# A change to a kernel

A Trainium2 kernel in raw Bass. Each change is traced through the code before it is run; then its result is given, and at the end why.

## The inputs

From the reference program:

~~~python
D_MODEL = 1024
BATCH = 1
SEQ = 256
DEPTH = 2
N_META = 16
LEAD = 128
PAD = LEAD - N_META
Q_BLOCK = 128
CHUNK = 64
EPS = 1e-6
NEG_INF = -1e30
MLA_HEADS = 8
MLA_Q_LORA = 256
MLA_KV_LORA = 128
MLA_NOPE = 64
MLA_ROPE = 32
MLA_V = 64
MLA_QK = MLA_NOPE + MLA_ROPE
MLA_VW = MLA_HEADS * MLA_V
ROPE_THETA = 10000.0
GLA_HEADS = 4
GLA_DK = 64
GLA_DV = 128
GLA_KW = GLA_HEADS * GLA_DK
GLA_VW = GLA_HEADS * GLA_DV
GLA_GATE_RANK = 16
GLA_GATE_NORM = 16.0
HGRN_HEADS = 4
HGRN_DK = 128
HGRN_DV = 128
HGRN_KW = HGRN_HEADS * HGRN_DK
HGRN_VW = HGRN_HEADS * HGRN_DV
N_BRANCH = 3
IN_SPLITS = (MLA_Q_LORA, MLA_KV_LORA, MLA_ROPE, GLA_KW, GLA_KW, GLA_VW, GLA_GATE_RANK, GLA_VW, HGRN_KW, HGRN_KW, HGRN_VW, HGRN_VW, N_BRANCH * D_MODEL)
IN_COLS = sum(IN_SPLITS)
D_FF = 2816
N_EXPERTS = 8
TOP_K = 2
D_EXPERT = 3584
MOE_BLOCK = 128
N_DENSE = (DEPTH + 1) // 2
N_MOE = DEPTH // 2
kernel_name = 'hybrid_mla_gla_hgrn2_moe_block'
~~~

The reference program's inputs, by name, type and shape:

~~~text
x: float32 [1, 256, 1024]
meta_tokens: float32 [16, 1024]
attn_norm: float32 [2, 1024]
w_in: float32 [2, 1024, 7088]
mla_cq_norm: float32 [2, 256]
w_mla_uq: float32 [2, 256, 768]
mla_ckv_norm: float32 [2, 128]
w_mla_ukv: float32 [2, 128, 1024]
mla_q_norm: float32 [2, 96]
mla_k_norm: float32 [2, 96]
w_gla_g2: float32 [2, 16, 256]
b_gla_g: float32 [2, 256]
gla_o_norm: float32 [2, 128]
hgrn_lower_bounds: float32 [2, 512]
hgrn_o_norm: float32 [2, 128]
w_mla_o: float32 [2, 512, 1024]
w_gla_o: float32 [2, 512, 1024]
w_hgrn_o: float32 [2, 512, 1024]
w_out: float32 [2, 1024, 1024]
ffn_norm: float32 [2, 1024]
w_ff_gate: float32 [1, 1024, 2816]
w_ff_up: float32 [1, 1024, 2816]
w_ff_down: float32 [1, 2816, 1024]
w_router: float32 [1, 1024, 8]
b_router: float32 [1, 8]
w_exp_gate: float32 [1, 8, 1024, 3584]
w_exp_up: float32 [1, 8, 1024, 3584]
w_exp_down: float32 [1, 8, 3584, 1024]
~~~

## The kernel

This version passes the check below. Parts that the changes do not touch are left out, as marked.

~~~python
from contextlib import ExitStack
import concourse.bass as bass
import numpy as np
from concourse import mybir
F32, F32R, I32 = mybir.dt.float32, mybir.dt.float32r, mybir.dt.int32
ALU = mybir.AluOpType
ACT = mybir.ActivationFunctionType
AX = mybir.AxisListType
P = 128
D = 1024
KD = D // P
META = 16
SEQ = 256
# ... lines 14 to 18 left out
HEADS, NOPE, ROPE, VDIM = 8, 64, 32, 64
QK = NOPE + ROPE
CH = 64
# ... lines 22 to 27 left out
NE = 8
DE = 3584
SWAP = np.roll(np.arange(ROPE), ROPE // 2)
COL = dict(dq=0, dkv=256, kr=384, gq=416, gk=672, gv=928, gd=1440, r=1456,
# ... lines 32 to 44 stand in the diff
    for name, n in (("attn", 8), ("ffn", 8), ("cq", 2), ("ckv", 1), ("qn", 1), ("kn", 1), ("bg", 2),
                    ("glao", 1), ("hgrno", 1), ("lb", 4)):
        PCOL[name] = at
# ... lines 48 to 83 left out
def dense_tile(a, layer, kind, i):
# ... lines 85 to 89 left out
    elif kind in ("fg", "fu"):
# ... lines 91 to 94 left out
    else:
# ... lines 96 to 102 left out
        if kind == "v":
            c0 = COL["gv"] + i * P if i < 4 else COL["hi"] + (i - 4) * P
        elif kind in ("f", "q"):
            c0 = COL["hf" if kind == "f" else "hq"] + i * P
        else:
            c0 = COL[kind] + i * P
# ... lines 109 to 117 left out
def la_steps(layer, unit):
    if unit == 0:
        at = [("gz", 0, 3), ("scan", 0, 5), ("mul1", 0, 10), ("mul2", 0, 12), ("mul3", 0, 14)]
        vt = 20
    else:
        at = [("pre", 0, 5), ("scan", 0, 6), ("mul1", 0, 9), ("mul2", 0, 11), ("mul3", 0, 12)]
        vt = 13
    at += [("vt", c, vt + c) for c in range(3)]
    late = vt + 3 + (unit == 0)
# ... lines 127 to 144 left out
        at = 2 * (g0 + kinds.index(("gd", 0))) + 2
# ... lines 146 to 155 left out
        for unit, first in enumerate((("gd", 0), ("f", 0), ("f", 2))):
# ... lines 157 to 160 left out
    order = [(slot, s) for slot in sorted(side) for s in side[slot]]
    shares = dict(pe={}, act={}, dve={})
    for slot, s in order:
        for engine, late in zip(shares, (0, *LATE.get(s[1], (0, 0)))):
            shares[engine].setdefault(slot + late, []).append(s)
    return jobs, shares
def bass_hybrid_trunk(nc, A, out):
    jobs, shares = build_schedule()
    NG = len(jobs)
    parts, outputs, of_job = 0, 0, []
    nexp, nsilu, ngate = 0, 0, 0
    for layer, kind, i in jobs:
# ... lines 173 to 193 left out
    for e, (engine, have) in enumerate(zip(shares, (PE_PART, ACT_PART, DVE_PART))):
# ... lines 195 to 206 left out
    with ExitStack() as ctx:
        def sb(name, shape, dt=F32, c=ctx):
            return c.enter_context(nc.sbuf_tensor(name, shape, dt))
        def sem(name):
            return ctx.enter_context(nc.semaphore(name))
        bank = [ctx.enter_context(nc.psum_tensor(f"bank{i}", [P, 512], F32)) for i in range(8)]
# ... lines 213 to 215 left out
        C = sb("C", [P, A["consts"].shape[1]])
# ... lines 217 to 226 left out
        at = 0
# ... lines 228 to 230 left out
        ident, ones = C[:, cc["ident"]], C[:, cc["ones"]]
# ... lines 232 to 252 left out
        S = sb("S", [P, 4, 4, P], c=tok)
# ... lines 254 to 280 left out
        HL = sb("HL", [P, NF, T], F32R, dense)
        XH = sb("XH", [P, KD, T], F32R, dense)
# ... lines 283 to 322 stand in the diff
        ones_landed, const_landed, par_landed, small_landed = (
            sem("ones_landed"), sem("const_landed"), sem("par_landed"), sem("small_landed"))
        small_used = sem("small_used")
        zeroed, sq_added = sem("zeroed"), sem("sq_added")
        hi_made, lo_made = sem("hi_made"), sem("lo_made")
        stream_done = sem("stream_done")
        bank_free = [sem("bank0_free"), sem("bank1_free")]
        norm_sq, norm_sum, norm_r, u_ready = sem("norm_sq"), sem("norm_sum"), sem("norm_r"), sem("u_ready")
# ... lines 331 to 340 left out
        mlanded = [sem(f"mlanded{i}") for i in range(MRAW)]
        router_landed = sem("router_landed")
        moe_const, turned_u, turned_h = sem("moe_const"), sem("turned_u"), sem("turned_h")
        u_whole, u_hi = sem("u_whole"), sem("u_hi")
        utok_made, acc_loaded = sem("utok_made"), sem("acc_loaded")
        logits_ready, router_diff, router_exp = sem("logits_ready"), sem("router_diff"), sem("router_exp")
        chosen, ranked, items_ready = sem("chosen"), sem("ranked"), sem("items_ready")
        sel_ready, slots_set, pair_landed = sem("sel_ready"), sem("slots_set"), sem("pair_landed")
        slot_row_made, w_made, slots_filled = sem("slot_row_made"), sem("w_made"), sem("slots_filled")
# ... lines 350 to 360 stand in the diff
                self.eng, self.s, self.n = eng, s, 0
            def __call__(self, ins):
                ins.then_inc(self.s, 1)
                self.n += 1
            def wait(self):
                self.eng.wait_ge(self.s, self.n)
# ... lines 367 to 371 left out
        def expert_chunk(e, k):
            return A["w_exp"][bass.ds(e, 1), k, :, :].rearrange("o p c -> (o p) c")
# ... lines 374 to 379 left out
        for g, (_, kind, i) in enumerate(jobs):
# ... lines 381 to 393 left out
        def _(sp):
# ... lines 395 to 397 left out
            for g, (layer, kind, i) in enumerate(jobs):
# ... lines 399 to 403 left out
                if kind == "gk" and i == 0:
# ... lines 405 to 407 left out
                    sp.dma_start(wuq[:], A["w_uq"][layer]).then_inc(small_landed, 16)
                    sp.dma_start(wukv[:], A["w_ukv"][layer]).then_inc(small_landed, 16)
                    sp.dma_start(wg2[:], A["w_gla_g2"][layer]).then_inc(small_landed, 16)
                if g >= RAW:
                    sp.wait_ge(stream_done, of_job[g - RAW]["part"] + of_job[g - RAW]["parts"])
                src, (r, c) = tile_source(layer, kind, i)
                sp.dma_start(raw[g % RAW][:, 0:r * c].rearrange("p (r c) -> p r c", r=r), src).then_inc(landed[g % RAW], 16)
            last_wo = J(DEPTH - 1, "wo", 3)
# ... lines 416 to 437 stand in the diff
                    sp.wait_ge(chunk_done, i * ITEM + (k - MRAW + 1))
                    load_chunk(e, k)
                e = sp.value_load(it_i[0:1, bass.ds(i + 1, 1)], min_val=0, max_val=NE - 1)
                for k in range(MRAW):
                    sp.wait_ge(chunk_done, i * ITEM + (ITEM + k - MRAW + 1))
                    load_chunk(e, k)
            e = sp.value_load(it_i[0:1, bass.ds(n_before, 1)], min_val=0, max_val=NE - 1)
            for k in range(MRAW, ITEM):
                sp.wait_ge(chunk_done, n_before * ITEM + (k - MRAW + 1))
# ... lines 447 to 455 stand in the diff
                if g in squares_at and squares_at[g][1]:
                    phase, m = squares_at[g]
# ... lines 458 to 460 left out
                    pool.tensor_tensor(gt[:, 0, :], gt[:, 0, :], gt[:, m, :], ALU.add).then_inc(sq_added, 1)
                if kind == "wo" and ORDER[i // 4] == 1:
                    for half in range(2):
# ... lines 464 to 468 left out
                        pool.tensor_tensor(mixed[:, m, c], mixed[:, m, c], gate_of(b, m)[:, c], ALU.add).then_inc(mix_done, 1)
# ... lines 470 to 476 stand in the diff
            pool.wait_ge(slots_set, 16)
            pool.wait_ge(pair_landed, 16)
            pool.wait_ge(slot_row_made, 1)
            pool.wait_ge(w_made, 1)
            for b in range(2):
                for n in range(2):
                    pool.indirect_dma_start(slots, bass.IndirectOffsetOnAxis(slot_row[:, b, n:n + 1], 0),
# ... lines 484 to 522 stand in the diff
            A_ = nc.scalar.activation
# ... lines 524 to 537 left out
            def raw_hi(m):
                drained(act, norm_after[1] + m)
                A_(XH[:, m, :], hT[:, m, :], ACT.Copy,
                   scale=par[:, 0, PCOL["ffn"] + m:PCOL["ffn"] + m + 1]).then_inc(x_hi, 1)
# ... lines 542 to 561 left out
            def evacuate(g):
# ... lines 563 to 568 left out
                ps = bank[o % 2][:, c]
# ... lines 570 to 664 left out
            def la(unit, name, i):
                scale = 1.0 / 16 if unit % 3 == 0 else 1.0
                layer = unit // 3
                L = bank[6 + i % 2]
# ... lines 669 to 698 left out
                elif name == "kt":
# ... lines 700 to 704 left out
                    else:
                        A_(KLT[0:CH, 3, :], L[0:CH, 0:256], ACT.Copy).then_inc(la_act, 1)
                elif name == "o":
                    act.wait_ge(la_psum, N(unit, name, i, "pe"))
                    for n, rows in enumerate((P, P) if asks(layer) else (P, P, META)):
                        st(A_(ob[0:rows, i % 2, n * P:(n + 1) * P], L[0:rows, n * P:(n + 1) * P], ACT.Square,
                              accum_out=rl[0:rows, i % 2, n:n + 1]))
                    st.wait()
# ... lines 713 to 721 stand in the diff
                square(0, m)
# ... lines 723 to 729 left out
            for g in range(NG):
# ... lines 731 to 741 left out
                for half in range(2):
                    if half == 0 and g:
                        mixture_hi(g - 1)
                    if half == 0 and g in squares_at:
# ... lines 746 to 753 stand in the diff
                        if takes(ACT_PART, s):
# ... lines 755 to 757 left out
            for b in range(2):
                st(A_(row_r[:, b:b + 1], bank[2 + b][:, 0:1], ACT.Ln, bias=eps[:, 0:1], scale=1.0 / D))
# ... lines 760 to 770 stand in the diff
                    A_(utok[:, b, half * 512:(half + 1) * 512], bank[6 * b + half][:], ACT.Copy,
                       scale=row_r[:, b:b + 1]).then_inc(utok_made, 1)
            act.wait_ge(router_diff, 1)
            A_(top[:, :, 2], top[:, :, 2], ACT.Exp).then_inc(router_exp, 1)
            for b in range(2):
                for half in range(2):
# ... lines 777 to 810 stand in the diff
            E = nc.vector
            TT, TS, STT, CP = E.tensor_tensor, E.tensor_scalar, E.scalar_tensor_tensor, E.tensor_copy
# ... lines 813 to 844 left out
            def evacuate(g):
# ... lines 846 to 851 left out
                ps = bank[o % 2][:, c]
# ... lines 853 to 1041 left out
            def la(unit, name, i):
                layer, u = divmod(unit, 3)
                L = bank[6 + i % 2]
# ... lines 1045 to 1090 left out
                elif name == "ds":
                    dve.wait_ge(la_psum, N(unit, name, i, "pe"))
                    where = [(2 * i, 0, 64), (2 * i + 1, 64, 128)] if u == 0 else [(i, 0, 128)]
                    for c in range(4):
                        for n, (h, a, b) in enumerate(where):
                            ps = L[a:b, c * P:(c + 1) * P]
# ... lines 1097 to 1163 left out
            st(TT(lbp[:, 0, 0, :], lbt[:, 1, :], lbt[:, 1, :], ALU.subtract))
            st.wait()
# ... lines 1166 to 1183 stand in the diff
                        zero_pads()
                    phase += 1
                for half in range(2):
                    if half == 1:
                        evacuate(g)
                    elif g:
                        finish(g - 1)
# ... lines 1191 to 1198 stand in the diff
            dve.wait_ge(logits_ready, 1)
            R = lambda n: rt[:, n, :, :]
            lg, e1, s1, lg2, e2, s2, cs, gs, tmp = (R(n) for n in range(9))
# ... lines 1202 to 1218 left out
            TT(cs, s1, s2, ALU.add).then_inc(chosen, 1)
            TT(top[:, :, 2], top[:, :, 1], top[:, :, 0], ALU.subtract).then_inc(router_diff, 1)
            nb, end, start = (R(9 + n)[:, 0, :] for n in range(3))
            at = rt[:, 0:2, :, :]
            st(E.memset(start[:, 0:1], 0.0))
            dve.wait_ge(ranked, 1)
# ... lines 1225 to 1235 stand in the diff
            st.wait()
            st(E.tensor_reduce(slot[:].rearrange("p b n -> p n b"), at, AX.X, ALU.add))
# ... lines 1238 to 1240 left out
            for b in range(2):
                ins = TS(sel[:, b, :], iota, slot_min[:, b:b + 1], None, ALU.is_equal)
                if b == 0:
# ... lines 1244 to 1255 stand in the diff
            st(TT(ended, MC[0:1, 0:16].rearrange("p (n o) -> p n o", o=1).broadcast_to([1, 16, NE]),
                  end[0:1, :].rearrange("p (o e) -> p o e", o=1).broadcast_to([1, 16, NE]), ALU.is_ge))
# ... lines 1258 to 1260 left out
            TS(it_i[:], item_f[:], float(NE - 1), None, ALU.min).then_inc(items_ready, 1)
            st(CP(nit_i[:, 0:1], end[0:1, NE - 1:NE]))
            TS(nit_i[:, 1:2], end[0:1, NE - 1:NE], 1.0, None, ALU.subtract).then_inc(items_ready, 1)
            dve.wait_ge(router_exp, 1)
# ... lines 1265 to 1305 stand in the diff
            def norm(phase):
                for k in range(1, KD, 2) if phase == 0 else (KD - 2, KD - 1):
# ... lines 1308 to 1323 left out
            def stream(g, half):
# ... lines 1325 to 1346 left out
                first = kind != "fd" or i % 3 == 0
# ... lines 1348 to 1434 left out
            def la(unit, name, i):
                layer, u = divmod(unit, 3)
                L = bank[6 + i % 2]
# ... lines 1438 to 1582 left out
            def gather():
                for half in range(2):
# ... lines 1585 to 1653 stand in the diff
def constants():
    c = {n: np.zeros((P, w), np.float32) for n, w in CONSTS}
# ... lines 1656 to 1658 left out
    half = ROPE // 2
# ... lines 1660 to 1663 left out
    for c0, q0, n in ((0, META + P, T), (T, META, META + P), (T + META + P, 0, META)):
# ... lines 1665 to 1671 left out
    moe = np.concatenate([np.tile(np.arange(P)[None, :], (P, 1)), p[:, None] < p[None, :],
                          np.zeros((P, P))], 1).astype(np.float32)
    moe[:, 2 * P] = -1
# ... lines 1675 to 1685 stand in the diff
    ins["tokens"] = np.ascontiguousarray(tokens.T.reshape(KD, P, T).transpose(1, 0, 2))
    par = np.zeros((P, DEPTH, NPAR), np.float32)
    src = dict(attn="attn_norm", ffn="ffn_norm", cq="mla_cq_norm", ckv="mla_ckv_norm", qn="mla_q_norm",
               kn="mla_k_norm", bg="b_gla_g", glao="gla_o_norm", hgrno="hgrn_o_norm", lb="hgrn_lower_bounds")
    for name, key in src.items():
        v = np.asarray(a[key])
        for layer in range(DEPTH):
            rows = min(P, v.shape[1])
# ... lines 1694 to 1705 left out
    for g, (layer, kind, i) in enumerate(jobs):
        tile = dense_tile(a, layer, kind, i)
        ins["w_dense"][g, :, 0:tile.shape[1]] = tile
# ... lines 1709 to 1719 stand in the diff
    from concourse.bass_utils import run_bass_kernel_spmd as _run
    nc = _bacc.Bacc("TRN2", target_bir_lowering=False, num_devices=1)
    arrays = {f"in_{n}": a for n, a in lay_out(inputs).items()}
    A = {n[3:]: nc.dram_tensor(n, a.shape, mybir.dt.from_np(a.dtype), kind="ExternalInput").ap()
# ... lines 1724 to 1727 left out
~~~

## The check

Each version is built for the chip and then run in the instruction-level simulator with its race detector on. The run must end, and the outputs must be finite and agree with the reference within bounds. A version can fail by a data race, a semaphore race, a deadlock, NaN or inf, wrong values, a read of memory that it has not written, or a refusal by the build. The simulator fills memory that was never written with NaN and refuses most reads of bytes that still belong to an earlier tile.

## Change 1, to the kernel above

~~~diff
--- before.py
+++ after.py
@@ -32,13 +32,35 @@
            hq=1968, hf=2480, hi=2992, hg=3504, gate=4016)
 BLOCKS = ((0, META), (META, P), (META + P, P))
 RAW, HI, LOOK, LOOK_LO = 6, 4, 3, 2
-MRAW, MHI, MLOOK = 7, 6, 4
-EC = 512
-N_BL = DE // EC
-GU = 4 * N_BL
+MRAW = 14
+ROWS = 32
+N_T = 3
+CAP = ROWS * N_T
+NQ = P // ROWS
+MAX_ITEMS = 13
+PAIR_W = 2 + 2 * NQ
+DQ = D // NQ
+STRIPS = ((0, 1024), (1024, 1024), (2048, 1024), (3072, 512))
 N_DN = DE // P // 2
+def expert_order():
+    order, ends = [], []
+    for s, (c0, w) in enumerate(STRIPS):
+        n = 2048 // w
+        for which in range(2):
+            order += [(s, which, kt, n) for kt in range(0, KD, n)]
+            ends.append(len(order) - 1)
+    return order, ends[0::2], ends[1::2]
+GATE_UP, GATE_END, UP_END = expert_order()
+GU = len(GATE_UP)
 ITEM = GU + N_DN
-GATHER_AT = 34
+TURN_AT = 34
+def turned_at(s, t, h, q):
+    return STRIPS[s][0] * N_T // NQ + (t * (STRIPS[s][1] // (NQ * P)) + h) * P + q * ROWS
+def h_block(f):
+    s = min(f // 8, 3)
+    n = STRIPS[s][1] // (NQ * P)
+    q, h = divmod(f - 8 * s, n)
+    return s, h, q
 PCOL = {}
 def param_columns():
     at = 0
@@ -283,40 +305,36 @@
         XL = sb("XL", [P, KD, T], F32R, dense)
         dense.close()
         mix.close()
-        mhi_last = sb("mhi_last", [P, 2048], F32R)
-        hh = sb("hh", [P, DE // P, P], F32R)
-        hl = sb("hl", [P, DE // P, P], F32R)
-        xh = sb("xh", [P, KD, P], F32R)
-        xl = sb("xl", [P, KD, P], F32R)
+        turned_hs = sb("turned_hs", [P, DE * CAP // P])
+        xt = sb("xt", [P, KD, CAP])
         utok = sb("utok", [P, 2, D])
         acc = sb("acc", [P, 2, D])
-        sg = sb("sg", [P, EC])
-        hs = sb("hs", [P, EC])
-        ysb = sb("ysb", [P, D])
+        sg = sb("sg", [P, N_T * DQ])
+        hs = sb("hs", [P, N_T * DQ])
+        ysb = sb("ysb", [P, N_T, DQ])
+        y_last = sb("y_last", [P, N_T, DQ])
         xtok = sb("xtok", [P, D])
-        mlanding = ExitStack()
-        mraw = [sb(f"mraw{i}", [P, 2048], c=mlanding) for i in range(MRAW)]
-        mlanding.close()
-        mlo = [sb(f"mlo{i}", [P, 2048], F32R) for i in range(MRAW)]
-        mhi = [sb(f"mhi{i}", [P, 2048], F32R) for i in range(MHI - 1)] + [mhi_last]
         sel = sb("sel", [P, 2, P])
-        MC = sb("MC", [P, P * 3])
-        iota, tri, least = MC[:, 0:P], MC[:, P:2 * P], MC[:, 2 * P:2 * P + NE]
         rt = sb("rt", [P, 14, 2, NE])
         slot, top = sb("slot", [P, 2, 2]), sb("top", [P, 2, 4])
         row_r, slot_min = sb("row_r", [P, 2]), sb("slot_min", [P, 2])
-        pair = sb("pair", [P, 2, 2, 2])
         slot_row = sb("slot_row", [P, 2, 2], I32)
         iit = sb("iit", [1, 16 * NE])
         item_f = sb("item_f", [1, 16])
         it_i = sb("it_i", [1, 16], I32)
         nit_i = sb("nit_i", [1, 2], I32)
-        next_pair, this_pair = sb("next_pair", [P, 2]), sb("this_pair", [P, 2])
+        next_pair, this_pair = sb("next_pair", [P, 2]), sb("this_pair", [P, N_T, 2])
+        late = sb("late", [P, 4976])
+        chunk = [sb(f"chunk{i}", [P, 2048]) for i in range(MRAW)]
+        MC = sb("MC", [P, P * 3])
+        pair = sb("pair", [P, 2, 2, PAIR_W])
+        iota, tri, least = MC[:, 0:P], MC[:, P:2 * P], MC[:, 2 * P:2 * P + NE]
         next_row, this_row = next_pair[:].bitcast(I32), this_pair[:].bitcast(I32)
-        this_w = this_pair[:, 1:2]
-        slots = nc.dram_tensor("slots", (13 * P, 2), F32, kind="Internal").ap()
+        slots = nc.dram_tensor("slots", ((MAX_ITEMS + 1) * CAP, PAIR_W), F32, kind="Internal").ap()
         u_rows = nc.dram_tensor("u_rows", (3 * P, D), F32, kind="Internal").ap()
-        y_rows = nc.dram_tensor("y_rows", (3 * P, D), F32, kind="Internal").ap()
+        ysum = acc[:].rearrange("p b d -> p (b d)")[:, 0:N_T * DQ].rearrange("p (t c) -> p t c", t=N_T)
+        y_rows = nc.dram_tensor("y_rows", (3 * P * NQ, DQ), F32, kind="Internal").ap()
+        y_whole = y_rows.rearrange("(r q) c -> r (q c)", q=NQ)
         landed = [sem(f"landed{i}") for i in range(RAW)]
         x_landed = [sem(f"x_landed{i}") for i in range(KD // 2)]
         zero_made, pair_added = sem("zero_made"), sem("pair_added")
@@ -350,11 +368,10 @@
         pairs_loaded, this_made, rows_landed = sem("pairs_loaded"), sem("this_made"), sem("rows_landed")
         u_stored, h_stored, y_added, rows_added = sem("u_stored"), sem("h_stored"), sem("y_added"), sem("rows_added")
         row_step = sem("row_step")
-        x_gathered, xh_made, xl_made = sem("x_gathered"), sem("xh_made"), sem("xl_made")
-        mhi_made, mlo_made, chunk_done = sem("mhi_made"), sem("mlo_made"), sem("chunk_done")
-        sg_made, h_made, h_turned, hh_made, hl_made = (
-            sem("sg_made"), sem("h_made"), sem("h_turned"), sem("hh_made"), sem("hl_made"))
-        y_half_made = sem("y_half_made")
+        x_gathered, x_front, x_back = sem("x_gathered"), sem("x_front"), sem("x_back")
+        chunk_done, sg_made, h_made, h_turned = sem("chunk_done"), sem("sg_made"), sem("h_made"), sem("h_turned")
+        front_kept, back_kept, y_made = sem("front_kept"), sem("back_kept"), sem("y_made")
+        y_gathered = sem("y_gathered")
         out_stored, rows_stored, last_made = sem("out_stored"), sem("rows_stored"), sem("last_made")
         class Steps:
             def __init__(self, eng, s):
@@ -416,22 +433,22 @@
             sp.wait_ge(stream_done, last_wo["part"] + last_wo["parts"])
             sp.wait_ge(mix_done, 16 * DEPTH)
             sp.dma_start(MC[:], A["moe_consts"]).then_inc(moe_const, 16)
+            sp.dma_start(pair[:].rearrange("p b n t -> p (b n t)"), A["pair_rows"]).then_inc(pair_landed, 16)
             def load_chunk(e, k):
-                sp.dma_start(mraw[k % MRAW][:], expert_chunk(e, k)).then_inc(mlanded[k % MRAW], 16)
+                sp.dma_start(chunk[k % MRAW][:], expert_chunk(e, k)).then_inc(mlanded[k % MRAW], 16)
             for k in range(MRAW):
                 load_chunk(0, k)
-            sp.dma_start(slots, A["slot_rows"]).then_inc(slots_set, 16)
-            sp.dma_start(pair[:].rearrange("p b n t -> p (b n t)"), A["pair_rows"]).then_inc(pair_landed, 16)
+            sp.dma_start(slots.rearrange("(p r) t -> p (r t)", p=ROWS), A["slot_rows"]).then_inc(slots_set, 16)
             sp.wait_ge(zeroed, 2)
             sp.dma_start(u_rows[SEQ:SEQ + P, :], xtok[:]).then_inc(u_stored, 16)
-            sp.dma_start(y_rows[SEQ:SEQ + P, :], xtok[:]).then_inc(h_stored, 16)
+            sp.dma_start(y_whole[SEQ:SEQ + P, :], xtok[:]).then_inc(h_stored, 16)
             sp.wait_ge(utok_made, 4)
             sp.dma_start(u_rows[0:SEQ, :].rearrange("(b p) d -> p b d", p=P), utok[:]).then_inc(u_stored, 16)
             sp.wait_ge(acc_loaded, 4)
-            sp.dma_start(y_rows[0:SEQ, :].rearrange("(b p) d -> p b d", p=P), acc[:]).then_inc(h_stored, 16)
+            sp.dma_start(y_whole[0:SEQ, :].rearrange("(b p) d -> p b d", p=P), acc[:]).then_inc(h_stored, 16)
             sp.wait_ge(items_ready, 2)
-            n_items = sp.value_load(nit_i[0:1, 0:1], min_val=1, max_val=12)
-            n_before = sp.value_load(nit_i[0:1, 1:2], min_val=0, max_val=11)
+            n_items = sp.value_load(nit_i[0:1, 0:1], min_val=1, max_val=MAX_ITEMS)
+            n_before = sp.value_load(nit_i[0:1, 1:2], min_val=0, max_val=MAX_ITEMS - 1)
             with nc.Fori(0, n_before, engines=bass.OrderedEngineSet([sp.engine]), hint_back_edge=True) as i:
                 e = sp.value_load(it_i[0:1, bass.ds(i, 1)], min_val=0, max_val=NE - 1)
                 for k in range(MRAW, ITEM):
@@ -447,9 +464,9 @@
                 load_chunk(e, k)
             sp.wait_ge(rows_added, n_before + 1)
             sp.dma_start(out[0].rearrange("(p r) d -> p (r d)", p=P),
-                         y_rows[0:SEQ, :].rearrange("(p r) d -> p (r d)", p=P)).then_inc(out_stored, 16)
+                         y_whole[0:SEQ, :].rearrange("(p r) d -> p (r d)", p=P)).then_inc(out_stored, 16)
             sp.wait_ge(out_stored, 16)
-            sp.wait_ge(rows_stored, 16)
+            sp.wait_ge(rows_stored, 16 * N_T)
         @block.gpsimd
         def _(pool):
             for g, (layer, kind, i) in enumerate(jobs):
@@ -470,7 +487,7 @@
             pool.wait_ge(norm_r, len(norm_before) + 2)
             pool.memset(xtok[:], 0.0).then_inc(zeroed, 1)
             pool.wait_ge(items_ready, 2)
-            n_before = pool.value_load(nit_i[0:1, 1:2], min_val=0, max_val=11)
+            n_before = pool.value_load(nit_i[0:1, 1:2], min_val=0, max_val=MAX_ITEMS - 1)
             pool.wait_ge(u_stored, 32)
             pool.wait_ge(h_stored, 32)
             pool.sem_inc(rows_added, 1)
@@ -484,39 +501,40 @@
                                             pair[:, b, n, :], None).then_inc(slots_filled, 16)
             pool.wait_ge(slots_filled, 64)
             def load_pairs(i):
-                pool.dma_start(this_pair[:], slots[bass.ds(i * P, P), :]).then_inc(pairs_loaded, 16)
-                pool.dma_start(next_pair[:], slots[bass.ds(i * P + P, P), :]).then_inc(pairs_loaded, 16)
-                pool.wait_ge(pairs_loaded, i * 32 + 32)
+                for q in range(NQ):
+                    pool.dma_start(this_pair[q * ROWS:(q + 1) * ROWS, :, :],
+                                   slots[bass.ds(i * CAP, CAP), 2 + 2 * q:4 + 2 * q].rearrange(
+                                       "(t p) c -> p t c", p=ROWS)).then_inc(pairs_loaded, 16)
+                pool.dma_start(next_pair[0:CAP, :], slots[bass.ds(i * CAP + CAP, CAP), 0:2]).then_inc(pairs_loaded, 16)
+                pool.wait_ge(pairs_loaded, i * (16 * (NQ + 1)) + 16 * (NQ + 1))
                 pool.sem_inc(this_made, 1)
             def next_rows(i):
                 load_pairs(i)
                 pool.wait_ge(x_gathered, i * 2 + 2)
                 pool.sem_inc(row_step, 1)
-                pool.indirect_dma_start(xtok[:], None, u_rows[:],
-                                        bass.IndirectOffsetOnAxis(next_row[:, 0:1], 0)).then_inc(rows_landed, 16)
+                pool.indirect_dma_start(xtok[0:CAP, :], None, u_rows[:],
+                                        bass.IndirectOffsetOnAxis(next_row[0:CAP, 0:1], 0)).then_inc(rows_landed, 16)
             def add_rows(i):
-                pool.wait_ge(y_half_made, i * 2 + 4)
-                pool.sem_inc(row_step, 1)
-                pool.indirect_dma_start(y_rows[:], bass.IndirectOffsetOnAxis(this_row[:, 0:1], 0), ysb[:], None,
-                                        compute_op=ALU.add).then_inc(y_added, 16)
-                pool.wait_ge(y_added, i * 16 + 16)
+                for t in range(N_T):
+                    pool.wait_ge(y_made, i * N_T + (N_T + t + 1))
+                    pool.sem_inc(row_step, 1)
+                    pool.indirect_dma_start(y_rows[:], bass.IndirectOffsetOnAxis(this_row[:, t, 0:1], 0), ysb[:, t, :],
+                                            None, compute_op=ALU.add).then_inc(y_added, 16)
+                pool.wait_ge(y_added, i * (16 * N_T) + 16 * N_T)
                 pool.sem_inc(rows_added, 1)
             with nc.Fori(0, n_before, engines=bass.OrderedEngineSet([pool.engine]), hint_back_edge=True) as i:
                 next_rows(i)
                 add_rows(i)
-            load_pairs(n_before)
-            pool.wait_ge(this_made, n_before + 1)
-            pool.wait_ge(x_gathered, n_before * 2 + 2)
-            pool.sem_inc(row_step, 1)
-            pool.indirect_dma_start(xtok[:], None, y_rows[:],
-                                    bass.IndirectOffsetOnAxis(this_row[:, 0:1], 0)).then_inc(rows_landed, 16)
-            for k in range(MLOOK - 1):
-                pool.wait_ge(chunk_done, n_before * ITEM + (ITEM + k - MRAW + 1))
-                pool.memset(mraw[k % MRAW][:], 0.0).then_inc(mlanded[k % MRAW], 16)
-            pool.wait_ge(last_made, 2)
+            next_rows(n_before)
+            for t in range(N_T):
+                pool.indirect_dma_start(y_last[:, t, :], None, y_rows[:],
+                                        bass.IndirectOffsetOnAxis(this_row[:, t, 0:1], 0)).then_inc(y_gathered, 16)
             pool.wait_ge(out_stored, 16)
-            pool.indirect_dma_start(out[0], bass.IndirectOffsetOnAxis(this_row[:, 0:1], 0), utok[:, 0, :], None,
-                                    bounds_check=SEQ - 1, oob_is_err=False).then_inc(rows_stored, 16)
+            for t in range(N_T):
+                pool.wait_ge(last_made, t + 1)
+                pool.indirect_dma_start(out[0].rearrange("r (q c) -> (r q) c", q=NQ),
+                                        bass.IndirectOffsetOnAxis(this_row[:, t, 0:1], 0), ysum[:, t, :], None,
+                                        bounds_check=SEQ * NQ - 1, oob_is_err=False).then_inc(rows_stored, 16)
         @block.scalar
         def _(act):
             st = Steps(act, act_step)
@@ -713,9 +731,6 @@
                     st(A_(rl[:, i % 2, :], rl[:, i % 2, :], ACT.Ln, bias=eps[:, 0:1], scale=1.0 / P))
                     st.wait()
                     A_(rl[:, i % 2, :], rl[:, i % 2, :], ACT.Exp, scale=-0.5).then_inc(la_act, 1)
-            def expert_hi(k, landings):
-                act.wait_ge(mlanded[k % MRAW], landings)
-                A_(mhi[k % MHI][:], mraw[k % MRAW][:], ACT.Copy).then_inc(mhi_made, 1)
             act.dma_start(C[:, 0:2 * P], A["consts"][:, 0:2 * P]).then_inc(ones_landed, 16)
             act.preload_act_table_set("natural_log_exp_and_others")
             for m in range(0, KD, 2):
@@ -746,8 +761,6 @@
                         square(*squares_at[g])
                         if squares_at[g][0] == 1:
                             raw_hi(squares_at[g][1])
-                    if half == 0 and g >= NG - (MLOOK - 1):
-                        expert_hi(g - NG + MLOOK - 1, 16)
                     if half == 1:
                         evacuate(g)
                     for s in shares["act"].get(2 * g + half, ()):
@@ -760,11 +773,6 @@
             st.wait()
             A_(row_r[:], row_r[:], ACT.Exp, scale=-0.5).then_inc(norm_r, 1)
             act.wait_ge(norm_r, phase + 1)
-            def gathered_hi(first):
-                for half in range(2):
-                    act.wait_ge(x_gathered, first + half)
-                    A_(xh[:, 4 * half:4 * half + 4, :].rearrange("p k s -> p (k s)"), bank[4 + half][:],
-                       ACT.Copy).then_inc(xh_made, 1)
             for b in range(2):
                 for half in range(2):
                     act.wait_ge(turned_u, 2 * b + half + 1)
@@ -777,34 +785,36 @@
                     act.wait_ge(turned_h, 2 * b + half + 1)
                     A_(acc[:, b, half * 512:(half + 1) * 512], bank[2 + 4 * b + half][:], ACT.Copy).then_inc(acc_loaded, 1)
             act.wait_ge(items_ready, 2)
-            n_items = act.value_load(nit_i[0:1, 0:1], min_val=1, max_val=12)
+            n_items = act.value_load(nit_i[0:1, 0:1], min_val=1, max_val=MAX_ITEMS)
             act.sem_inc(sg_made, 1)
-            act.sem_inc(y_half_made, 2)
-            gathered_hi(1)
+            act.sem_inc(y_made, N_T)
+            act.wait_ge(x_gathered, 1)
+            A_(xt[:, 0:4, :].rearrange("p k s -> p (k s)"), bank[4][:, 0:4 * CAP], ACT.Copy).then_inc(x_front, 1)
+            act.preload_act_table_set("silu_and_others")
             with nc.Fori(0, n_items, engines=bass.OrderedEngineSet([act.engine]), hint_back_edge=True) as i:
-                act.preload_act_table_set("silu_and_others")
-                expert_hi(MLOOK - 1, i * (ITEM // MRAW) * 16 + 16)
                 for k in range(ITEM):
-                    act.wait_ge(chunk_done, i * ITEM + (k + 1))
-                    if k % 4 == 1 and k < GU:
-                        act.wait_ge(h_made, i * N_BL + (k // 4 + 1))
-                        A_(sg[:], bank[0][:], ACT.Silu).then_inc(sg_made, 1)
-                    if k % 4 == 2 and 6 <= k <= GU + 2:
-                        j = (k - 6) // 4
-                        act.wait_ge(h_turned, i * N_BL + (j + 1))
-                        A_(hh[:, 4 * j:4 * j + 4, :].rearrange("p f s -> p (f s)"), bank[6][:],
-                           ACT.Copy).then_inc(hh_made, 1)
-                    if k == GATHER_AT + 1:
-                        gathered_hi(i * 2 + 3)
+                    if k in GATE_END:
+                        s_ = GATE_END.index(k)
+                        w = STRIPS[s_][1] // NQ
+                        act.wait_ge(chunk_done, i * ITEM + (k + 1))
+                        act.wait_ge(h_made, i * len(STRIPS) + (s_ + 1))
+                        A_(sg[:, 0:2 * w], bank[0][:, 0:2 * w], ACT.Silu)
+                        A_(sg[:, 2 * w:3 * w], bank[1][:, 0:w], ACT.Silu).then_inc(sg_made, 1)
+                    if k - 1 in UP_END:
+                        s_ = UP_END.index(k - 1)
+                        at, n = turned_at(s_, 0, 0, 0), turned_at(s_, 2, 0, 0) - turned_at(s_, 0, 0, 0)
+                        act.wait_ge(h_turned, i * (2 * len(STRIPS)) + (2 * s_ + 1))
+                        A_(turned_hs[:, at:at + n], bank[6][:, 0:n], ACT.Copy).then_inc(front_kept, 1)
+                    if k == TURN_AT:
+                        act.wait_ge(x_gathered, i * 2 + 3)
+                        A_(xt[:, 0:4, :].rearrange("p k s -> p (k s)"), bank[6][:, 0:4 * CAP],
+                           ACT.Copy).then_inc(x_front, 1)
                     if k == ITEM - 1:
+                        act.wait_ge(chunk_done, i * ITEM + ITEM)
                         act.wait_ge(this_made, i + 1)
                         act.wait_ge(rows_added, i + 1)
-                        for half in range(2):
-                            A_(ysb[:, half * 512:(half + 1) * 512], bank[2 + half][:], ACT.Copy,
-                               scale=this_w).then_inc(y_half_made, 1)
-                    if k < ITEM - 1:
-                        n = k + MLOOK
-                        expert_hi(n % ITEM, (i * (ITEM // MRAW) + (n // MRAW + 1)) * 16)
+                        for t in range(N_T):
+                            A_(ysb[:, t, :], bank[4 + t // 2][:, t % 2 * DQ:(t % 2 + 1) * DQ], ACT.Copy, scale=this_pair[:, t, 1:2]).then_inc(y_made, 1)
         @block.vector
         def _(dve):
             st = Steps(dve, dve_step)
@@ -1166,18 +1176,12 @@
             st(TT(lbp[:, 1, 0, :], lbt[:, 3, :], lbt[:, 1, :], ALU.subtract))
             st.wait()
             TS(lbp[:, :, 1, :], lbp[:, :, 0, :], -1.0, 1.0, ALU.mult, ALU.add).then_inc(lb_ready, 1)
-            def expert_lo(k, made):
-                dve.wait_ge(mhi_made, made)
-                TT(mlo[k % MRAW][:], mraw[k % MRAW][:], mhi[k % MHI][:].bitcast(F32),
-                   ALU.subtract).then_inc(mlo_made, 1)
             phase = 1
             for g in range(NG):
                 if g in ff_start:
                     raw_lo(KD - 1)
                 if g + LOOK_LO < NG:
                     split_lo(g + LOOK_LO)
-                if g == NG - 2:
-                    expert_lo(0, 1)
                 if g in norm_before:
                     if g not in ff_start:
                         norm(phase, gains[phase])
@@ -1191,8 +1195,6 @@
                     for s in shares["dve"].get(2 * g + half, ()):
                         if takes(DVE_PART, s):
                             (mla if s[1] in MLA_NAMES else la)(*s)
-            for k in range(1, MLOOK - 2):
-                expert_lo(k, k + 1)
             dve.wait_ge(moe_const, 16)
             dve.wait_ge(router_landed, 32)
             dve.wait_ge(norm_r, phase + 1)
@@ -1225,11 +1227,12 @@
             cnt = bank[5][:, 16:24]
             st(TT(nb, cnt, least, ALU.is_gt))
             st.wait()
-            st(STT(nb, cnt, float(P), nb, ALU.is_gt, ALU.add))
-            st.wait()
+            for full in range(1, (SEQ + CAP - 1) // CAP):
+                st(STT(nb, cnt, float(full * CAP), nb, ALU.is_gt, ALU.add))
+                st.wait()
             st(E.tensor_tensor_scan(start[:, 1:NE], nb[:, 0:NE - 1], nb[:, 0:NE - 1], 0.0, ALU.add, ALU.bypass))
             st.wait()
-            st(STT(gs, start.rearrange("p (o e) -> p o e", o=1).broadcast_to([P, 2, NE]), float(P),
+            st(STT(gs, start.rearrange("p (o e) -> p o e", o=1).broadcast_to([P, 2, NE]), float(CAP),
                    bank[5][:, 0:16].rearrange("p (b e) -> p b e", b=2), ALU.mult, ALU.add))
             st.wait()
             st(TT(at, rt[:, 2:6:3, :, :], rt[:, 7:8, :, :].broadcast_to([P, 2, 2, NE]), ALU.mult))
@@ -1244,12 +1247,6 @@
                     st(ins)
                 else:
                     ins.then_inc(sel_ready, 1)
-            def gathered_lo(first):
-                for half in range(2):
-                    dve.wait_ge(xh_made, first + half)
-                    TT(xl[:, 4 * half:4 * half + 4, :].rearrange("p k s -> p (k s)"), bank[4 + half][:],
-                       xh[:, 4 * half:4 * half + 4, :].rearrange("p k s -> p (k s)").bitcast(F32),
-                       ALU.subtract).then_inc(xl_made, 1)
             st(TT(end, start, nb, ALU.add))
             st.wait()
             ended = iit[:].rearrange("p (n e) -> p n e", e=NE)
@@ -1265,41 +1262,45 @@
             st(TS(top[:, :, 3], top[:, :, 2], 1.0, None, ALU.add))
             st.wait()
             dve.wait_ge(pair_landed, 16)
-            st(E.reciprocal(pair[:, :, 0, 1], top[:, :, 3]))
-            st.wait()
-            TT(pair[:, :, 1, 1], pair[:, :, 0, 1], top[:, :, 2], ALU.mult).then_inc(w_made, 1)
+            st(E.reciprocal(pair[:, :, 0, 3], top[:, :, 3]))
+            st.wait()
+            st(TT(pair[:, :, 1, 3], pair[:, :, 0, 3], top[:, :, 2], ALU.mult))
+            st.wait()
+            for q in range(1, NQ):
+                ins = CP(pair[:, :, :, 3 + 2 * q], pair[:, :, :, 3])
+                if q < NQ - 1:
+                    st(ins)
+                else:
+                    ins.then_inc(w_made, 1)
             TS(slot_row[:], slot[:], 0.0, None, ALU.add).then_inc(slot_row_made, 1)
             dve.sem_inc(h_made, 1)
-            dve.sem_inc(hl_made, 1)
+            dve.wait_ge(x_gathered, 2)
+            CP(xt[:, 4:8, :].rearrange("p k s -> p (k s)"), bank[5][:, 0:4 * CAP]).then_inc(x_back, 1)
             dve.wait_ge(items_ready, 2)
-            n_items = dve.value_load(nit_i[0:1, 0:1], min_val=1, max_val=12)
-            gathered_lo(1)
+            n_items = dve.value_load(nit_i[0:1, 0:1], min_val=1, max_val=MAX_ITEMS)
             with nc.Fori(0, n_items, engines=bass.OrderedEngineSet([dve.engine]), hint_back_edge=True) as i:
-                for k in (MLOOK - 2, MLOOK - 1):
-                    expert_lo(k, i * ITEM + (k + 1))
                 for k in range(ITEM):
-                    dve.wait_ge(chunk_done, i * ITEM + (k + 1))
-                    if k % 4 == 3 and k < GU:
-                        j = k // 4
-                        dve.wait_ge(sg_made, i * N_BL + (j + 2))
-                        dve.wait_ge(hl_made, i * N_BL + (j + 1))
-                        TT(hs[:], sg[:], bank[1][:], ALU.mult).then_inc(h_made, 1)
-                    if k % 4 == 2 and 6 <= k <= GU + 2:
-                        j = (k - 6) // 4
-                        dve.wait_ge(hh_made, i * N_BL + (j + 1))
-                        TT(hl[:, 4 * j:4 * j + 4, :].rearrange("p f s -> p (f s)"), bank[6][:],
-                           hh[:, 4 * j:4 * j + 4, :].rearrange("p f s -> p (f s)").bitcast(F32),
-                           ALU.subtract).then_inc(hl_made, 1)
-                    if k == GATHER_AT + 1:
-                        gathered_lo(i * 2 + 3)
-                    if k < ITEM - 2:
-                        expert_lo((k + MLOOK) % ITEM, i * ITEM + (k + MLOOK + 1))
-            dve.wait_ge(rows_landed, n_items * 16)
-            dve.wait_ge(u_stored, 32)
-            for half in range(2):
-                f = slice(half * 512, (half + 1) * 512)
-                dve.wait_ge(y_half_made, n_items * 2 + (half + 1))
-                TT(utok[:, 0, f], ysb[:, f], xtok[:, f], ALU.add).then_inc(last_made, 1)
+                    if k in UP_END:
+                        s_ = UP_END.index(k)
+                        w = STRIPS[s_][1] // NQ
+                        dve.wait_ge(sg_made, i * len(STRIPS) + (s_ + 2))
+                        dve.wait_ge(chunk_done, i * ITEM + (k + 1))
+                        TT(hs[:, 0:2 * w], sg[:, 0:2 * w], bank[2][:, 0:2 * w], ALU.mult)
+                        TT(hs[:, 2 * w:3 * w], sg[:, 2 * w:3 * w], bank[3][:, 0:w], ALU.mult).then_inc(h_made, 1)
+                    if k - 1 in UP_END:
+                        s_ = UP_END.index(k - 1)
+                        at, n = turned_at(s_, 2, 0, 0), STRIPS[s_][1] // NQ
+                        dve.wait_ge(h_turned, i * (2 * len(STRIPS)) + (2 * s_ + 2))
+                        CP(turned_hs[:, at:at + n], bank[7][:, 0:n]).then_inc(back_kept, 1)
+                    if k == TURN_AT:
+                        dve.wait_ge(x_gathered, i * 2 + 4)
+                        CP(xt[:, 4:8, :].rearrange("p k s -> p (k s)"), bank[7][:, 0:4 * CAP]).then_inc(x_back, 1)
+            dve.wait_ge(this_made, n_items)
+            dve.wait_ge(y_gathered, 16 * N_T)
+            dve.wait_ge(h_stored, 32)
+            for t in range(N_T):
+                dve.wait_ge(y_made, n_items * N_T + (t + 1))
+                TT(ysum[:, t, :], ysb[:, t, :], y_last[:, t, :], ALU.add).then_inc(last_made, 1)
         @block.tensor
         def _(pe):
             MM, TR = pe.matmul, pe.transpose
@@ -1585,69 +1586,76 @@
                     for k in range(4):
                         for b in range(2):
                             c0 = (4 * half + k) * P
-                            ins = MM(bank[4 + half][:, k * P:(k + 1) * P], utok[:, b, c0:c0 + P], sel[:, b, :],
+                            ins = MM(bank[4 + half][:, k * CAP:(k + 1) * CAP], utok[:, b, c0:c0 + P], sel[:, b, 0:CAP],
                                      start=b == 0, stop=b == 1)
                     ins.then_inc(x_gathered, 1)
             def turn_rows():
                 for half in range(2):
                     for k in range(4):
                         c0 = (4 * half + k) * P
-                        ins = TR(bank[4 + half][:, k * P:(k + 1) * P], xtok[:, c0:c0 + P], ident)
+                        ins = TR(bank[6 + half][:, k * CAP:(k + 1) * CAP], xtok[0:CAP, c0:c0 + P], ident[0:CAP, 0:CAP])
                     ins.then_inc(x_gathered, 1)
             pe.wait_ge(sel_ready, 1)
             gather()
             pe.wait_ge(acc_loaded, 4)
             pe.wait_ge(items_ready, 2)
-            n_items = pe.value_load(nit_i[0:1, 0:1], min_val=1, max_val=12)
+            n_items = pe.value_load(nit_i[0:1, 0:1], min_val=1, max_val=MAX_ITEMS)
             with nc.Fori(0, n_items, engines=bass.OrderedEngineSet([pe.engine]), hint_back_edge=True) as i:
                 for k in range(ITEM):
-                    pe.wait_ge(mhi_made, i * ITEM + (k + 1))
-                    h, l = mhi[k % MHI], mlo[k % MRAW]
+                    pe.wait_ge(mlanded[k % MRAW], i * (ITEM // MRAW * 16) + (k // MRAW + 1) * 16)
+                    w_ = chunk[k % MRAW]
                     if k < GU:
-                        j, up, half = k // 4, k // 2 % 2, k % 2
-                        if k < 2:
-                            pe.wait_ge(xl_made, i * 2 + (k + 1))
-                        if k % 4 == 0:
-                            pe.wait_ge(sg_made, i * N_BL + (j + 1))
-                        if k % 4 == 2:
-                            pe.wait_ge(h_made, i * N_BL + (j + 1))
-                        ps = bank[up][:]
-                        for r in range(4):
-                            c, kt = slice(r * EC, (r + 1) * EC), 4 * half + r
-                            MM(ps, xh[:, kt, :], h[:, c], start=kt == 0, stop=False)
-                            MM(ps, xl[:, kt, :], h[:, c], start=False, stop=False)
-                        pe.wait_ge(mlo_made, i * ITEM + (k + 1))
-                        for r in range(4):
-                            c, kt = slice(r * EC, (r + 1) * EC), 4 * half + r
-                            ins = MM(ps, xh[:, kt, :], l[:, c], start=False, stop=kt == KD - 1)
+                        s_, up, kt0, n = GATE_UP[k]
+                        w = STRIPS[s_][1] // NQ
+                        if k == 0:
+                            pe.wait_ge(x_front, i + 1)
+                            pe.wait_ge(x_back, i + 1)
+                        if kt0 == 0:
+                            pe.wait_ge(h_made if up else sg_made, i * len(STRIPS) + (s_ + 1))
+                        for r in range(n):
+                            for t in range(N_T):
+                                for q in range(NQ):
+                                    ins = MM(bank[2 * up + t // 2][q * ROWS:(q + 1) * ROWS, t % 2 * w:(t % 2 + 1) * w],
+                                             xt[:, kt0 + r, t * ROWS:(t + 1) * ROWS],
+                                             w_[:, (r * NQ + q) * w:(r * NQ + q + 1) * w],
+                                             start=kt0 + r == 0 and t % 2 == 0, stop=kt0 + r == KD - 1,
+                                             skip_group_check=t < 2)
                     else:
                         d = k - GU
-                        if d % 2 == 0:
-                            pe.wait_ge(hl_made, i * N_BL + (d // 2 + 2))
                         if d == 0:
-                            pe.wait_ge(y_half_made, i * 2 + 2)
-                        for f in range(2):
-                            for n in range(2):
-                                c = slice(f * D + n * 512, f * D + (n + 1) * 512)
-                                ps = bank[2 + n][:]
-                                MM(ps, hh[:, 2 * d + f, :], h[:, c], start=d == 0 and f == 0, stop=False)
-                                MM(ps, hl[:, 2 * d + f, :], h[:, c], start=False, stop=False)
-                        pe.wait_ge(mlo_made, i * ITEM + (k + 1))
-                        for f in range(2):
-                            for n in range(2):
-                                c = slice(f * D + n * 512, f * D + (n + 1) * 512)
-                                ins = MM(bank[2 + n][:], hh[:, 2 * d + f, :], l[:, c],
-                                         start=False, stop=d == N_DN - 1 and f == 1)
+                            pe.wait_ge(y_made, i * N_T + N_T)
+                        for r in range(2):
+                            f = 2 * d + r
+                            s_, h, q_ = h_block(f)
+                            if f == STRIPS[s_][0] // P:
+                                pe.wait_ge(front_kept, i * len(STRIPS) + (s_ + 1))
+                                pe.wait_ge(back_kept, i * len(STRIPS) + (s_ + 1))
+                            for t in range(N_T):
+                                at = turned_at(s_, t, h, q_)
+                                for q in range(NQ):
+                                    ins = MM(bank[4 + t // 2][q * ROWS:(q + 1) * ROWS, t % 2 * DQ:(t % 2 + 1) * DQ],
+                                             turned_hs[:, at:at + ROWS],
+                                             w_[:, (r * NQ + q) * DQ:(r * NQ + q + 1) * DQ],
+                                             start=f == 0 and t % 2 == 0, stop=f == DE // P - 1,
+                                             skip_group_check=t < 2)
                     ins.then_inc(chunk_done, 1)
-                    if k % 4 == 1 and 5 <= k <= GU + 1:
-                        j = (k - 5) // 4
-                        pe.wait_ge(h_made, i * N_BL + (j + 2))
-                        pe.wait_ge(hl_made, i * N_BL + (j + 1))
-                        for f in range(4):
-                            ins = TR(bank[6][:, f * P:(f + 1) * P], hs[:, f * P:(f + 1) * P], ident)
-                        ins.then_inc(h_turned, 1)
-                    if k == GATHER_AT:
+                    if k - 1 in UP_END:
+                        s_ = UP_END.index(k - 1)
+                        pe.wait_ge(h_made, i * len(STRIPS) + (s_ + 2))
+                        if s_:
+                            pe.wait_ge(front_kept, i * len(STRIPS) + s_)
+                            pe.wait_ge(back_kept, i * len(STRIPS) + s_)
+                        n = STRIPS[s_][1] // NQ
+                        for t in range(N_T):
+                            for h in range(n // P):
+                                at = turned_at(s_, t, h, 0) - turned_at(s_, t // 2 * 2, 0, 0)
+                                ins = TR(bank[6 + t // 2][:, at:at + P], hs[:, t * n + h * P:t * n + (h + 1) * P], ident)
+                            if t:
+                                ins.then_inc(h_turned, 1)
+                    if k == TURN_AT:
                         pe.wait_ge(rows_landed, i * 16 + 16)
+                        pe.wait_ge(front_kept, i * len(STRIPS) + len(STRIPS))
+                        pe.wait_ge(back_kept, i * len(STRIPS) + len(STRIPS))
                         turn_rows()
 CONSTS = [("ident", P), ("ones", P), ("cos", T), ("smask", 432), ("cmask", P),
           ("reset", LP), ("pair", P)]
@@ -1675,11 +1683,14 @@
     return out, moe
 WEIGHTS = ["w_gla_g2", "w_router", "b_router"]
 def expert_chunks(a):
-    gu = [np.asarray(a[n])[0].reshape(NE, 2, 4, P, N_BL, EC).transpose(0, 4, 1, 3, 2, 5)
-          for n in ("w_exp_gate", "w_exp_up")]
-    gu = np.stack(gu, 2).reshape(NE, GU, P, 2048)
-    dn = np.asarray(a["w_exp_down"])[0].reshape(NE, N_DN, 2, P, D).transpose(0, 1, 3, 2, 4).reshape(NE, N_DN, P, 2048)
-    return np.ascontiguousarray(np.concatenate([gu, dn], 1))
+    out = np.empty((NE, ITEM, P, 2048), np.float32)
+    gu = [np.asarray(a[n])[0].reshape(NE, KD, P, DE) for n in ("w_exp_gate", "w_exp_up")]
+    for k, (s, which, kt, n) in enumerate(GATE_UP):
+        c0, w = STRIPS[s]
+        out[:, k] = gu[which][:, kt:kt + n, :, c0:c0 + w].transpose(0, 2, 1, 3).reshape(NE, P, 2048)
+    dn = np.asarray(a["w_exp_down"])[0].reshape(NE, N_DN, 2, P, D)
+    out[:, GU:] = dn.transpose(0, 1, 3, 2, 4).reshape(NE, N_DN, P, 2048)
+    return out
 def lay_out(a):
     ins = {n: np.ascontiguousarray(a[n]) for n in WEIGHTS + []}
     tokens = np.concatenate([np.asarray(a["meta_tokens"]), np.asarray(a["x"])[0]], 0)
@@ -1709,11 +1720,16 @@
     ins["params"] = par
     ins["consts"], ins["moe_consts"] = constants()
     p = np.arange(P, dtype=np.int32)
-    slot_rows, pair_rows = np.zeros((13, P, 2), np.int32), np.zeros((P, 2, 2, 2), np.int32)
-    slot_rows[:, :, 0] = SEQ + p
+    n = np.arange((MAX_ITEMS + 1) * CAP, dtype=np.int32)
+    slot_rows = np.zeros((n.size, PAIR_W), np.int32)
+    pair_rows = np.zeros((P, 2, 2, PAIR_W), np.int32)
+    slot_rows[:, 0] = SEQ + n % CAP
     pair_rows[..., 0] = p[:, None, None] + P * np.arange(2)[:, None]
-    ins["slot_rows"] = slot_rows.reshape(13 * P, 2).view(np.float32)
-    ins["pair_rows"] = pair_rows.reshape(P, 8).view(np.float32)
+    for q in range(NQ):
+        for rows in (slot_rows, pair_rows):
+            rows[..., 2 + 2 * q] = rows[..., 0] * NQ + q
+    ins["slot_rows"] = slot_rows.reshape(ROWS, -1).view(np.float32)
+    ins["pair_rows"] = pair_rows.reshape(P, -1).view(np.float32)
     return ins
 def kernel(**inputs):
     import concourse.bacc as _bacc
~~~

### Trace

1. Hunks in order.
- Constants: `MRAW = 14`, `CAP` 96, `STRIPS`, `GATE_UP`, `turned_at`, `h_block`.
- SBUF: the split buffers go. `turned_hs`, `xt`, `y_last`, a filler `late`, 14 `chunk` buffers and moved `MC`, `pair` come. `slots` is 1344 x 10 and `y_rows` is 1536 x 256.
- Semaphores: `x_front`, `x_back`, `front_kept`, `back_kept`, `y_made`, `y_gathered`.
- SP: early `pair` load, `chunk` loads, `y_whole`, `rows_stored` 48.
- Pool: five loads per item, three accumulates, three final gathers and scatters.
- ACT, DVE: the hi/lo splits go. Banks 0 to 7 are evacuated by strip.
- PE: fp32 matmuls into 32-partition column tiles; transposes into banks 6 and 7.
- Host: weight and row layouts.

2. Counts. Strips of 1024 have n=2, so 4 gate and 4 up chunks; the last has n=4, so 2 and 2. `GU` = 3*8+4 = 28, `N_DN` = 14, `ITEM` = 42 = 3*14. `GATE_END` is 3, 11, 19, 25 and `UP_END` 7, 15, 23, 27; the turns come at 8, 16, 24, 28.

3. Do 13 items suffice? `least` is -1 for expert 0, so that expert always gets one. With 512 pairs, eight nonempty experts need at most 8 + floor(504/96) = 13; with expert 0 empty, 1 + 7 + 5 = 13. The new loop tests counts over 96 and over 192, so up to 3 items per expert, enough for 256. `slots` has 14*96 rows; the last `next_pair` read ends at 13*96+96 = 1344. In bounds.

4. Chunk ring. SP reloads slot k%14 after `chunk_done` reaches i*42+k-13, the last use. PE waits for `mlanded` i*48+(k//14+1)*16: k=0 wants 16, k=41 wants 48, item 1 k=0 wants 64, the fourth landing. Each slot has its own semaphore, and the next load is issued only after a use that waited for the earlier landing. Closed.

5. Gate/up in PSUM. For kt=0, t=0 starts on each quadrant of bank 0, then t=1 writes columns w:2w without a start. Does t=1 add onto old data? The Trainium skill's PSUM page says a start clears bits over the whole bank in the quadrants written, and a clear bit overwrites. The t=0 start for quadrant q precedes t=1 there, columns are disjoint, and no later start falls in the chain. t=2 has its own bank. Columns: w=256 gives 512; operands are K=128, M=32, N=256, at output partitions 0/32/64/96. Legal; all 128 partitions get written.

6. Bank reuse, strip 1, item 0. Gate at k=8 waits for `sg_made` 2 (one seed plus ACT at k=3, which read banks 0 and 1). Up at k=12 waits for `h_made` 2 (DVE at k=7, banks 2 and 3). ACT's `sg` write at k=11 waits for `h_made` 2, after DVE's read. DVE's `hs` write at k=15 waits for `chunk_done` 16, and PE issued strip 0's transposes after chunk 8; the TensorE page states that matmuls complete in program order. Item 1's first trip wants 5, met by strip 3. Closed.

7. Transposes. For s=0, t=0,1 fill bank 6 columns 0 to 511 and t=2 fills bank 7 columns 0 to 255; `h_turned` becomes 1, then 2. ACT waits for 2s+1 and DVE for 2s+2. Before s>0 PE waits for `front_kept` and `back_kept` s. What guards s=0 of item 1? Its banks were read by the `xt` copies, and k=0 waits for `x_front` and `x_back` 2. In item 0, `acc_loaded` 4 covers the earlier reads of banks 6 and 7. `turned_hs` offsets are 0, 768, 1536, 2304, end 2688 = 3584*96/128. Filled exactly.

8. Down. f=24 gives s=3, h=0, q=0, matching the transposed column q*32+token. d=0 at k=28 waits only for strip 0 kept, done at k=8; f=24 at k=40 waits for strip 3, kept at k=28. No cycle. Banks 4 and 5 wait for `y_made` 3: item 0's seed, and the first `xt` copies were already waited for at k=0. Weight columns (r*4+q)*256 match host layout r*1024 + column.

9. `xt` and `xtok`. ACT and DVE overwrite `xt` after turn rows at k=34, past every gate matmul. Pool refills `xtok` after `x_gathered` 2i+2; PE turns it after `rows_landed` 16i+16. `ident[0:96,0:96]` with 96 rows gives a legal [128,96] output. The final `next_rows(n_before)` supplies the last item's landing, so PE does not hang; padding rows name `u_rows` 256 on, which were zeroed.

10. Pair records. Columns 2+2q hold row*4+q, columns 3+2q the weight; column 1 is host-zeroed. The loads total 80 per item against `i * 80 + 80`. Weights are made in column 3 after `pair_landed`, then copied with a wait in front. Is `this_pair` overwritten early? The next load follows `y_added` 48i+48, and those adds follow ACT's scaled reads through `y_made`. `next_pair` is safe through chunk completion, which followed its gather. Closed.

11. Three accumulates in flight on `y_rows`. The Trainium skill's DMA page warns that overlapping accumulates lose data. Within an item tokens are distinct, padding is 256+n%96, and quarter rows are token*4+q, so no row repeats; the 48 wait separates items. The printed `slots` scatters likewise wait only at 64, on distinct rows.

12. Ending. y_last is gathered after the previous item's adds, while SP only reads `y_rows`. DVE waits for `y_gathered` 48, `h_stored` 32 and `y_made`; `ysum` aliases `acc`, whose DMA read ended with `h_stored` 32. Scatters wait for `out_stored` and `last_made` t+1; padding indices start at 1024, above the bound 1023. `rows_stored` reaches 48.

13. Space and early landing. Tail words: 12318 up to `this_pair`, 4976 filler, 28672 for chunks, 424 for `MC` and `pair`: about 46390, against about 44066 before. The base below is left out, so no total can be formed. Do the early chunk, `MC` and `pair` loads hit live older tensors? They follow `stream_done` of the last `wo` and `mix_done` 32; the layout beneath is left out, so this stays open rather than found.

14. The printed counts, bank handovers and layouts all close. The riskiest new access is the early `chunk`/`pair` landing over older memory, guarded by `sp.wait_ge(mix_done, 16 * DEPTH)` and the `late` filler; next the unspaced accumulates, closed by distinct rows. The forecast is a pass, with a race on reused SBUF as the remaining risk.

Verdict before the run: it passes the check (chance of passing: 77 in 100).

### Result

The version passed the check. It also gave the right result on a Trainium2 chip.

## Why change 1 passed

A near version failed with a data race:

~~~text
PsumBankConflict: PSUM bank conflict (core 0): Activation READ(bank4) and the earlier DVE READ(bank4) both use PSUM bank 4, partitions 0-31, and nothing orders them: the earlier instruction is DVE instruction #1290 and engine Activation is only synchronized with DVE instructions through #1287.
[cut]
~~~

From that version to this one:

~~~diff
--- before.py
+++ after.py
@@ -1299,8 +1299,7 @@
             dve.wait_ge(y_gathered, 16 * N_T)
             dve.wait_ge(h_stored, 32)
-            dve.wait_ge(chunk_done, n_items * ITEM)
             for t in range(N_T):
-                STT(ysum[:, t, :], bank[4 + t // 2][:, t % 2 * DQ:(t % 2 + 1) * DQ], this_pair[:, t, 1:2], y_last[:, t, :],
-                    ALU.mult, ALU.add).then_inc(last_made, 1)
+                dve.wait_ge(y_made, n_items * N_T + (t + 1))
+                TT(ysum[:, t, :], ysb[:, t, :], y_last[:, t, :], ALU.add).then_inc(last_made, 1)
         @block.tensor
         def _(pe):
~~~

The riskiest place is the tail of the last item. The matmul result stays in banks 4 and 5, and ACT reads it there: `A_(ysb[:, t, :], bank[4 + t // 2][...], ..., scale=this_pair[:, t, 1:2]).then_inc(y_made, 1)`.

The near version also had DVE read `bank[4 + t // 2]` with an STT after `dve.wait_ge(chunk_done, n_items * ITEM)`. That wait orders DVE behind PE's matmuls, not behind ACT's reads of banks 4 and 5 in the last item. At `k == ITEM - 1` ACT waits for `chunk_done`, `this_made` and `rows_added`, none of which DVE raises; its `h_made` waits earlier in the trip are met by DVE instructions issued before the STT. Both engines could therefore read bank 4 at once; the message names this pair, on partitions 0-31.

Two reads suffice to conflict. The PSUM page says that ScalarE-read with VectorE-read in one bank and quadrant raises `PSUM_COLLISION`, so page and message agree.

In the passing version DVE reads `ysb` in SBUF instead of the bank, so ACT is the only reader there. `dve.wait_ge(y_made, n_items * N_T + (t + 1))` orders that read: the seed of 3 plus three per item makes the value arrive exactly when slice t of the last item is written. No chip run of the near version is shown.

The trace in hindsight. The forecast was right. Step 12 comes nearest: it lists "`y_gathered` 48, `h_stored` 32 and `y_made`" as the waits before the last sum. It never says that DVE thereby stays off banks 4 and 5 while ACT evacuates them, which is the risk the near version met. Step 8 guards those banks only against PE's next writes. Recounted, one phrase is false: step 1 has "Banks 0 to 7 are evacuated by strip", but in the loop banks 4 and 5 are emptied once per item, by ACT. 

The pass settles step 13's open doubts: the space fits, and the early `chunk`, `MC` and `pair` landings raced with nothing. That step rested on left-out lines. The three accumulates of step 11 also passed, and the result was right on the chip.

To carry over. When a change moves the last use of a PSUM result to another engine, check whether the first engine still reads that bank in its final loop trip: a wait on the matmul's semaphore does not order the two readers, and on trn2 two reads in one bank and quadrant collide.
